# A change to a kernel

A Trainium2 kernel in Tile. Each change is traced through the code before it is run; then its result is given, and at the end why.

## The inputs

From the reference program:

~~~python
D_MODEL = 1024
BATCH = 1
SEQ = 1024
DEPTH = 2
GRID_W = 64
CTX_LEN = 256
HEAD_DIM = 64
A_Q_HEADS = 4
A_KV_HEADS = 2
B_Q_HEADS = 4
B_KV_HEADS = 2
WINDOW = 128
Q_BLOCK = 128
LRU_WIDTH = 512
LRU_BLOCKS = 8
CONV_W = 4
CONV_LEFT = CONV_W // 2
LRU_C = 8.0
D_FF = 4 * D_MODEL
ROPE_BASE = 10000.0
EPS = 1e-6
NEG_INF = -1e30
A_Q = A_Q_HEADS * HEAD_DIM
A_KV = A_KV_HEADS * HEAD_DIM
B_Q = B_Q_HEADS * HEAD_DIM
B_KV = B_KV_HEADS * HEAD_DIM
IN_WIDTHS = (A_Q, A_KV, A_KV, B_Q, B_KV, B_KV, LRU_WIDTH, LRU_WIDTH)
IN_WIDTH = sum(IN_WIDTHS)
MIX_WIDTH = A_Q + B_Q + LRU_WIDTH
kernel_name = 'hybrid_headgroup_diffusion_block'
_drawn_inputs = setup_inputs
def setup_inputs(seed: int = 0) -> dict:
    key = jax.random.key(seed)
    ks = jax.random.split(key, 24)
    def nrm(k, shape, scale):
        return jax.random.normal(k, shape, jnp.float32) * scale
    def gain(k, shape):
        return 1.0 + 0.05 * jax.random.normal(k, shape, jnp.float32)
    hb = LRU_WIDTH // LRU_BLOCKS
    s = jax.random.uniform(ks[19], (DEPTH, 2, LRU_WIDTH), jnp.float32, 0.9, 0.999) ** (1.0 / LRU_C)
    return {
        'x': nrm(ks[0], (BATCH, SEQ, D_MODEL), 1.0),
        'c': nrm(ks[1], (BATCH, D_MODEL), 1.0),
        'ctx': nrm(ks[2], (BATCH, CTX_LEN, D_MODEL), 1.0),
        'c_ctx': nrm(ks[3], (D_MODEL,), 1.0),
        'w_mod': nrm(ks[4], (DEPTH, D_MODEL, 6 * D_MODEL), 0.5 * D_MODEL ** -0.5),
        'b_mod': nrm(ks[5], (DEPTH, 6 * D_MODEL), 0.01),
        'g_pre_mix': gain(ks[6], (DEPTH, D_MODEL)),
        'g_post_mix': gain(ks[7], (DEPTH, D_MODEL)),
        'g_pre_mlp': gain(ks[8], (DEPTH, D_MODEL)),
        'g_post_mlp': gain(ks[9], (DEPTH, D_MODEL)),
        'w_in': nrm(ks[10], (DEPTH, D_MODEL, IN_WIDTH), D_MODEL ** -0.5),
        'g_q_a': gain(ks[11], (DEPTH, HEAD_DIM)),
        'g_k_a': gain(ks[12], (DEPTH, HEAD_DIM)),
        'sink_b': nrm(ks[13], (DEPTH, B_Q_HEADS), 0.5),
        'conv_w': nrm(ks[14], (DEPTH, CONV_W, LRU_WIDTH), CONV_W ** -0.5),
        'conv_b': nrm(ks[15], (DEPTH, LRU_WIDTH), 0.01),
        'lru_w_a': nrm(ks[16], (DEPTH, 2, LRU_BLOCKS, hb, hb), hb ** -0.5),
        'lru_b_a': nrm(ks[17], (DEPTH, 2, LRU_WIDTH), 0.01),
        'lru_w_i': nrm(ks[18], (DEPTH, 2, LRU_BLOCKS, hb, hb), hb ** -0.5),
        'lru_b_i': nrm(ks[20], (DEPTH, 2, LRU_WIDTH), 0.01),
        'lru_lambda': jnp.log(s) - jnp.log1p(-s),
        'w_out': nrm(ks[21], (DEPTH, MIX_WIDTH, D_MODEL), MIX_WIDTH ** -0.5),
        'w_mlp_in': nrm(ks[22], (DEPTH, D_MODEL, D_FF), D_MODEL ** -0.5),
        'w_mlp_out': nrm(ks[23], (DEPTH, D_FF, D_MODEL), D_FF ** -0.5),
    }
def setup_inputs(seed=0):
    import zlib
    import numpy as np
    out = dict(_drawn_inputs(seed))
    spreads = {}
    factors = {'g_post_mix': 2.797,
     'g_post_mlp': 2.69,
     'g_q_a': 8.0,
     'g_k_a': 8.0,
     'sink_b': 64.0,
     'conv_b': 3.991,
     'lru_b_a': 39.116,
     'lru_b_i': 8.0}
    for name, (base, spread) in spreads.items():
        noise = np.random.default_rng([zlib.crc32(name.encode()), seed]).standard_normal(out[name].shape)
        drawn = base * np.exp(spread * noise) if base else spread * noise
        out[name] = __import__('jax').numpy.asarray(drawn.astype(out[name].dtype))
    for name, factor in factors.items():
        out[name] = (out[name] * factor).astype(out[name].dtype)
    return out
~~~

## The kernel

This version passes the check below. Parts that the changes do not touch are left out, as marked.

~~~python
from contextlib import ExitStack
import numpy as np
import concourse.bass as bass
import concourse.tile as tile
from concourse import mybir
from concourse._compat import with_exitstack
F32 = mybir.dt.float32
F32R = mybir.dt.float32r
AF = mybir.ActivationFunctionType
ALU = mybir.AluOpType
AX = mybir.AxisListType
PSUM = bass.MemoryType.PSUM
DRAM = bass.MemoryType.DRAM
P = 128
DM = 1024
SEQ = 1024
CTX = 256
DEPTH = 2
KD = DM // P
DFF = 4096
NFF = DFF // P
GRID_W = 64
HD = 64
ROPE_BASE = 10000.0
EPS = 1e-6
NEG = -1e30
LN_HALF = float(np.log(0.5))
J = 4
QKC = ((6, "kb", False, 0), (4, "b0", False, 0), (5, "b1", False, 0),
       (2, "ka", True, 1), (0, "a0", True, 0), (1, "a1", True, 0))
XGR = (8, 9, 12, 10, 13, 11, 14, 15)
AHEAD = {"in": 2, "v": 2, "out": 2, "w1": 1, "w2": 1}
LO_DVE = ("in", "v")
SQ_POOL = (2, 5, 7)
PRE_POOL = (2, 4, 6)
TOK = (512, 512, 256)
CT = 2
XR0, GR0 = 8, 12
SHUF = [(i + 16) % 32 for i in range(32)]
@with_exitstack
def tile_hybrid_backbone(ctx: ExitStack, tc: tile.TileContext, x, ctxt, cc, w_mod, b_mod, gains,
                         w_in, w_v, gqk, sink, conv, lruw, lrub, lam, w_out, w1, w2,
                         cos, sin, bmask, ident, blk, sel, out):
    nc = tc.nc
    const = ctx.enter_context(tc.tile_pool(name="const", bufs=1))
    dram = ctx.enter_context(tc.tile_pool(name="scratch", bufs=1, space=DRAM))
    upool = ctx.enter_context(tc.tile_pool(name="u", bufs=49))
    cpool = ctx.enter_context(tc.tile_pool(name="c", bufs=24))
    ppool = ctx.enter_context(tc.tile_pool(name="p", bufs=19))
    rawp = ctx.enter_context(tc.tile_pool(name="raw", bufs=3))
    wsp = ctx.enter_context(tc.tile_pool(name="wsp", bufs=3))
    small = ctx.enter_context(tc.tile_pool(name="small", bufs=2))
    ps_mm = ctx.enter_context(tc.tile_pool(name="ps_mm", bufs=3, space=PSUM))
    ps_sc = ctx.enter_context(tc.tile_pool(name="ps_sc", bufs=4, space=PSUM))
    ps_pv = ctx.enter_context(tc.tile_pool(name="ps_pv", bufs=1, space=PSUM))
    vec = nc.vector
    gp = nc.gpsimd
    mm = nc.tensor.matmul
# ... lines 59 to 62 left out
    def act(out, in_, func, **kw):
        want = tset.get(func)
        if want is not None and want != win["set"]:
            ld = nc.scalar.preload_act_table_set(want)
            for i in win["ins"]:
                tc.add_manual_dep(ld.ins, i.name, nosync, reason="table set")
            win.update(set=want, load=ld.ins, ins=[])
        r = nc.scalar.activation(out, in_, func, **kw)
        if want is not None:
            tc.add_manual_dep(r.ins, win["load"].name, nosync, reason="table set")
            win["ins"].append(r.ins)
        return r
    def weave(a, b, na=1, nb=1):
        live = [(a, na), (b, nb)]
        while live:
            for it in list(live):
                for _ in range(it[1]):
                    try:
                        next(it[0])
                    except StopIteration:
                        live.remove(it)
                        break
                    yield
    def run(g):
        for _ in g:
            pass
    def f(ap):
        return ap.bitcast(F32)
    def utile(tt, dt=F32, name="ut"):
        if tt == CT:
            return cpool.tile([P, CTX], dt, tag="c", name=name + "c")
        return upool.tile([P, 512], dt, tag="u", name=name)
    def ptile(n=512, dt=F32, name="pt"):
        return ppool.tile([P, n], dt, tag="p", name=name)
    def mmtile(n=512, name="mmt"):
        return ps_mm.tile([P, n], F32, tag="mm", name=name)
    def sctile(n=512, name="sct"):
        return ps_sc.tile([P, n], F32, tag="sc", name=name)
    def load_const(src, shape, name):
        t = const.tile(shape, F32, name=name)
        nc.sync.dma_start(out=t, in_=src)
        return t
    cc_sb = load_const(cc, [P, KD, 2], "cc_sb")
    lam_sb = load_const(lam, [P, DEPTH * 2 * 4], "lam_sb")
    H, xt0, rs0 = {}, {}, {}
    def x_in(tt, k):
        if tt == CT:
            return ctxt[:, k, :]
        return x[:, k, 512 * tt:512 * tt + 512]
    def start_x(tt):
        xt0[tt] = [utile(tt, name="xt") for k in range(KD)]
        for k in range(KD):
            nc.sync.dma_start(out=xt0[tt][k], in_=x_in(tt, k))
    start_x(2)
    start_x(0)
    bm_sb = load_const(b_mod, [P, DEPTH, 48, 2], "bm_sb")
    g_sb = load_const(gains, [P, DEPTH, 4, KD], "g_sb")
    sel_sb = load_const(sel, [P, 2], "sel_sb")
    id_sb = load_const(ident, [P, P], "id_sb")
    blk_sb = load_const(blk, [P, P], "blk_sb")
    gqk_sb = load_const(gqk, [P, DEPTH, 2], "gqk_sb")
    sink_sb = load_const(sink, [P, DEPTH, 4], "sink_sb")
# ... lines 125 to 127 left out
    kc = const.tile([P, 3], F32, name="kc")
# ... lines 129 to 132 left out
    mean_sb = const.tile([P, P], F32, name="mean_sb")
    vec.memset(mean_sb, 1.0 / DM)
    ones_sb = const.tile([P, HD], F32, name="ones_sb")
    vec.memset(ones_sb, 1.0)
    scol = const.tile([P, KD, 32], F32, name="scol")
    gp.memset(scol, 0.0)
    csig = const.tile([P, KD, 2], F32, name="csig")
    act(csig, cc_sb, AF.Tanh, scale=0.5)
# ... lines 141 to 143 left out
    sp = const.tile([P, 6, nl], F32, name="sp")
    ab, th, e, z, z2, ser = (sp[:, i, :] for i in range(6))
    vec.tensor_scalar(ab, lam_sb, -1.0, None, ALU.mult)
    vec.tensor_tensor(ab, ab, lam_sb, ALU.max)
    act(th, ab, AF.Tanh, scale=1.0 / 32.0)
# ... lines 149 to 152 left out
    for _ in range(4):
# ... lines 154 to 164 left out
    nsp = const.tile([P, DEPTH, 2, 4], F32, name="nsp")
    vec.scalar_tensor_tensor(th, ser, 2.0, th, ALU.mult, ALU.add)
    vec.tensor_scalar(nsp.rearrange("p a b c -> p (a b c)"), th, -4.0, None, ALU.mult)
    def rstd_of(ps, n):
        l = ptile(n, name="rl")
        act(l, ps, AF.Ln, bias=c_eps)
        y0 = ptile(n, name="ry0")
        act(y0, l, AF.Exp, scale=-0.5)
        vec.scalar_tensor_tensor(l, ps, EPS, y0, ALU.add, ALU.mult)
        vec.scalar_tensor_tensor(l, l, -0.5, y0, ALU.mult, ALU.mult)
        vec.scalar_tensor_tensor(y0, l, 1.5, y0, ALU.add, ALU.mult)
        return y0
    def sum_squares(tiles, n, res):
        acc = [None, None]
        for k, t in enumerate(tiles):
            s = ptile(n, name="sq")
# ... lines 181 to 189 left out
        ps = mmtile(n, "ssq")
        mm(ps, mean_sb, acc[0], start=True, stop=True)
        res.append(rstd_of(ps, n))
        yield
    for tt in (2, 0):
        rs0[tt] = []
        run(sum_squares(xt0[tt], TOK[tt], rs0[tt]))
    lrubh = const.tile([P, DEPTH, 2, 2, 4], F32, name="lrubh")
    gp.tensor_scalar(lrubh, lrub_sb, 0.5, None, ALU.mult)
    sink8 = const.tile([P, DEPTH, 4], F32, name="sink8")
    gp.tensor_scalar(sink8, sink_sb, 8.0, None, ALU.mult)
    idr_sb = const.tile([P, P], F32R, name="idr_sb")
    vec.tensor_copy(idr_sb, id_sb)
    mc = const.tile([P, 4, P], F32R, name="mc")
    gp.memset(f(mc), 0.0)
    mods = [const.tile([P, 48, 2], F32, name=f"mods{l}") for l in range(DEPTH)]
    def mod_block(l, b, early=False):
        pg = mmtile(256, "pg")
        for hf in range(2):
            if early:
                raws = [upool.tile([P, 2, 256], F32, tag="u", name="rawe") for _ in range(2)]
                for i, r in enumerate(raws):
                    nc.sync.dma_start(out=r, in_=w_mod[l, b, hf, :, 2 * i:2 * i + 2, :])
                cols = [raws[k // 2][:, k % 2, :] for k in range(4)]
            else:
                raw = rawp.tile([P, 4, 256], F32, tag="raw", name="rawm")
                nc.sync.dma_start(out=raw, in_=w_mod[l, b, hf])
                cols = [raw[:, k, :] for k in range(4)]
            for k in range(4):
                mm(pg[32 * k:32 * k + 32, :], scol[:, 4 * hf + k, :], cols[k],
                   start=(hf == 0), stop=(hf == 1), skip_group_check=True)
        rs = ptile(256, name="rs")
        act(rs, pg, AF.Copy)
        pt = mmtile(4, "ptm")
        for i in range(2):
            mm(pt[:, 2 * i:2 * i + 2], rs[:, P * i:P * i + P], sel_sb, start=True, stop=True,
               skip_group_check=True)
        vec.tensor_tensor(mods[l][:, 2 * b:2 * b + 2, :], pt.rearrange("p (a b) -> p a b", a=2),
                          bm_sb[:, l, 2 * b:2 * b + 2, :], ALU.add)
    coef = [const.tile([P, 4, KD, 2], F32, name=f"coef{l}") for l in range(DEPTH)]
    def make_coef(l, j):
        which, gi, plus = ((1, 0, 1.0), (2, 1, 0.0), (4, 2, 1.0), (5, 3, 0.0))[j]
        for s in range(2):
            vec.scalar_tensor_tensor(coef[l][:, j, :, s], mods[l][:, 8 * which:8 * which + 8, s], plus,
                                     g_sb[:, l, gi, :], ALU.add, ALU.mult)
    def co(l, j, k, tt):
        s = 1 if tt == CT else 0
        return coef[l][:, j, k, s:s + 1]
    def shift(l, which, k, tt):
        s = 1 if tt == CT else 0
        return mods[l][:, 8 * which + k, s:s + 1]
    xs = [[dram.tile([P, TOK[tt]], F32, name=f"xs{tt}_{k}") for k in range(KD)] for tt in range(3)]
    plan = []
    for l in range(DEPTH):
        plan += [("in", l, c, 0) for c, *_ in QKC]
        plan += [("in", l, c, 0) for c in XGR]
        plan += [("v", l, 0, 0), ("v", l, 1, 0)]
        plan += [("in", l, c, 1) for c, *_ in QKC]
        plan += [("out", l, n, g) for g in range(2) for n in range(KD)]
        seq = [j for j in range(NFF)] + [j for j in range(J)]
        prev = None
        for i in range(len(seq) + 1):
            if i < len(seq):
                plan.append(("w1", l, seq[i], i))
            if i:
                plan.append(("w2", l, seq[i - 1], i - 1))
    wq = {"next": 0, "dma": None}
    wt = {}
    def issue_w():
        if wq["next"] >= len(plan):
            return
        kind, l, i, _ = key = plan[wq["next"]]
# ... lines 262 to 264 left out
        raw = rawp.tile(shape, F32, tag="raw", name="raw")
        wq["dma"] = nc.sync.dma_start(out=raw, in_=src).ins
        hi = wsp.tile(shape, F32R, tag="hi", name="whi")
        act(hi, raw, AF.Copy)
        lo = wsp.tile(shape, F32R, tag="lo", name="wlo")
        (vec if kind in LO_DVE else gp).tensor_tensor(lo, raw, f(hi), ALU.subtract)
        wt[key] = (hi, lo)
    def weight(*key):
        ahead = plan.index(key) + AHEAD[key[0]]
        while wq["next"] <= min(ahead, len(plan) - 1):
            issue_w()
        return wt.pop(key)
    def late(dma):
        if wq["dma"] is not None:
            tc.add_manual_dep(dma.ins, wq["dma"].name, nosync, reason="behind the weights")
    def dense(ps, w, xin):
        hi, lo = w
        n = len(xin)
        for k in range(n):
            xh, xl = xin[k]
            mm(ps, hi[:, k, :], xh, start=(k == 0), stop=False)
            mm(ps, hi[:, k, :], xl, start=False, stop=False)
            mm(ps, lo[:, k, :], xh, start=False, stop=(k == n - 1))
    def prenorm(l, j, which, tt, xt, dst, rstd=None):
        n = TOK[tt]
        if rstd is None:
            rstd = []
            yield from sum_squares(xt, n, rstd)
        rstd = rstd[0]
        h = dst[tt] = []
        for k in range(KD):
            hi = utile(tt, F32R, "hhi")
            lo = utile(tt, F32R, "hlo")
            if k in PRE_POOL:
                gp.tensor_tensor(xt[k], xt[k], rstd, ALU.mult)
                act(xt[k], xt[k], AF.Identity, scale=co(l, j, k, tt), bias=shift(l, which, k, tt))
                act(hi, xt[k], AF.Copy)
                gp.tensor_tensor(lo, xt[k], f(hi), ALU.subtract)
            else:
                vec.scalar_tensor_tensor(xt[k], xt[k], co(l, j, k, tt), rstd, ALU.mult, ALU.mult)
                act(hi, xt[k], AF.Identity, bias=shift(l, which, k, tt))
                vec.scalar_tensor_tensor(lo, xt[k], shift(l, which, k, tt), f(hi), ALU.add, ALU.subtract)
            h.append((hi, lo))
            yield
    def postnorm(l, j, tt, y, src, dst):
        n = TOK[tt]
        rstd = []
        yield from sum_squares(y, n, rstd)
        rstd = rstd[0]
        for k in range(KD):
            xr = ptile(n, name="xres")
            late(nc.sync.dma_start(out=xr, in_=src(tt, k)))
            gp.tensor_tensor(y[k], y[k], rstd, ALU.mult)
            vec.scalar_tensor_tensor(y[k], y[k], co(l, j, k, tt), xr, ALU.mult, ALU.add)
            if dst is not None:
                nc.sync.dma_start(out=dst(tt, k), in_=y[k])
            yield
    def x_scr(tt, k):
        return xs[tt][k]
    def x_out(tt, k):
        return out[:, k, 512 * tt:512 * tt + 512]
    for b in range(8):
        mod_block(0, b, early=True)
    make_coef(0, 0)
    for tt in (2, 0):
        run(prenorm(0, 0, 0, tt, xt0[tt], H, rs0[tt]))
    def first_chain():
        start_x(1)
        yield
        yield from prenorm(0, 0, 0, 1, xt0[1], H)
    chain_last = first_chain()
    for l in range(DEPTH):
        wc = l < DEPTH - 1
        order = (2, 0, 1)
        outs = order if wc else (0, 1)
        first, last = (2, 0), (1,)
        f_out = [t for t in first if t in outs]
        qd = {(nm, tt): dram.tile([P, TOK[tt]], F32, name=f"q{nm}_{l}_{tt}")
              for nm in ("a0", "a1", "ka", "b0", "b1", "kb", "g0", "g1", "g2", "g3") for tt in range(3)}
        modq = list(range(8, 24)) if l == 0 else []
        def inproj(chunk, tts, evac, rnd=0):
            w = weight("in", l, chunk, rnd)
            for tt in tts:
                ps = mmtile(TOK[tt], "zin")
                dense(ps, w, H[tt])
                evac(tt, ps)
                yield
            if modq:
                mod_block(0, modq.pop(0))
        XR, XC, HS, GR = {}, {}, {}, {}
        def lru(c):
            w = [conv_sb[:, l, c, j:j + 1] for j in range(4)]
            cb = conv_sb[:, l, c, 4:5]
            graw = ptile(name="graw").rearrange("p (g j) -> p g j", g=4)
            gp.memset(graw, 0.0)
            for b in range(2):
                late(nc.sync.dma_start(out=graw[64 * b:64 * b + 64, :, 64 * b:64 * b + 64], in_=lruw[l, c, b]))
# ... lines 362 to 388 left out
            for d in range(2):
# ... lines 390 to 424 left out
                for tt in tts:
# ... lines 426 to 432 left out
                        h = utile(tt, name="hs")
# ... lines 434 to 436 left out
                    else:
# ... lines 438 to 440 left out
                        if tt in outs:
                            hs = HS[c, tt]
                            gp.tensor_tensor(hs, hs, h, ALU.add)
                            gp.tensor_tensor(hs, hs, GR[c, tt], ALU.mult)
                            nc.sync.dma_start(out=qd[f"g{c}", tt], in_=hs)
                    yield
        def qk_evac(nm, norm, gcol):
            def go(tt, ps):
                n = TOK[tt]
                zc = ptile(n, name="zc")
                act(zc, ps, AF.Copy)
                if norm:
                    sq = ptile(n, name="zsq")
                    act(sq, zc, AF.Square)
                    pn = sctile(n, "zn")
                    mm(pn, blk_sb, sq, start=True, stop=True)
                    rstd = rstd_of(pn, n)
                    vec.scalar_tensor_tensor(zc, zc, gqk_sb[:, l, gcol:gcol + 1], rstd, ALU.mult, ALU.mult)
                if tt != CT:
                    sh = ptile(n, name="zsh")
                    vec.stream_shuffle(sh, zc, SHUF)
                    tb = ptile(n, name="tcos")
                    late(nc.sync.dma_start(out=tb, in_=cos[:, 512 * tt:512 * tt + 512]))
                    gp.tensor_tensor(zc, zc, tb, ALU.mult)
                    tb = ptile(n, name="tsin")
                    late(nc.sync.dma_start(out=tb, in_=sin[:, 512 * tt:512 * tt + 512]))
                    gp.tensor_tensor(sh, sh, tb, ALU.mult)
                    vec.tensor_tensor(zc, zc, sh, ALU.add)
                nc.sync.dma_start(out=qd[nm, tt], in_=zc)
            return go
        def xr_evac(c):
            def go(tt, ps):
                t = utile(tt, name="xr")
                act(t, ps, AF.Copy)
                XR[c, tt] = t
            return go
        def gr_evac(c):
            def go(tt, ps):
                t = ptile(TOK[tt], name="gl")
                act(t, ps, AF.Copy)
                GR[c, tt] = t
            return go
        def qk_proj(tts, rnd, which):
            for i in which:
                chunk, nm, norm, gcol = QKC[i]
                yield from inproj(chunk, [t for t in tts if nm[0] == "k" or t in outs],
                                  qk_evac(nm, norm, gcol), rnd)
        def xg_proj(chunks):
            for c in chunks:
                if c < GR0:
                    yield from inproj(c, order, xr_evac(c - XR0))
                else:
                    yield from inproj(c, outs, gr_evac(c - GR0))
        V = {}
        def v_proj():
            wv = [weight("v", l, hf, 0) for hf in range(2)]
            for tt in order:
                for s in range(0, TOK[tt], 256):
                    vt = upool.tile([P, 2, 256], F32, tag="u", name="vt")
                    for i in range(2):
                        o = s + P * i
                        ps = mmtile(256, "vps")
                        for k in range(KD):
                            whi, wlo = wv[k // 4]
                            hh, hl = H[tt][k]
                            mm(ps, hh[:, o:o + P], whi[:, k % 4, :], start=(k == 0), stop=False)
                            mm(ps, hh[:, o:o + P], wlo[:, k % 4, :], start=False, stop=False)
                            mm(ps, hl[:, o:o + P], whi[:, k % 4, :], start=False, stop=(k == KD - 1))
                        act(vt[:, i, :], ps, AF.Copy)
                        V[tt, o // P] = vt[:, i, :]
                        yield
        feat = {tt: [None] * 8 for tt in outs}
        def split(tt, t):
            hi = utile(tt, F32R, "fhi")
            act(hi, t, AF.Copy)
            lo = utile(tt, F32R, "flo")
            gp.tensor_tensor(lo, t, f(hi), ALU.subtract)
            return hi, lo
        KS = {}
        def kstacks(br):
            for tt in order:
                n = TOK[tt]
                kf = ptile(n, name="kf")
                nc.sync.dma_start(out=kf, in_=qd["k" + br, tt])
                for g in range(2):
                    own = slice(64 * g, 64 * g + 64)
                    oth = slice(64 - 64 * g, 128 - 64 * g)
                    kh = utile(tt, F32R, "kh")
                    kl = utile(tt, F32R, "kl")
                    vec.tensor_copy(kh[own], kf[own])
                    act(kh[oth], kf[own], AF.Copy)
                    vec.tensor_tensor(kl[0:64], kf[own], f(kh[own]), ALU.subtract)
                    gp.memset(f(kl[64:65]), -1.0)
                    KS[br, g, tt] = kh, kl
                    yield
        def attend_prep(tt, g, br, slot, res):
# ... lines 537 to 541 left out
            QS, QM = [], []
# ... lines 543 to 556 left out
            mx = small.tile([P, 2, 4, 4], F32, tag="mx", name="mx")
# ... lines 558 to 594 left out
            for qc in range(nq):
                mm(pm[:, P * qc:P * qc + P], mc[:, qc, :], idr_sb, start=True, stop=True,
                   skip_group_check=True)
            for h in range(2):
                o = 64 * slot + 32 * h
                act(QM[h][64:65, :], pm[o:o + 1, :], AF.Copy)
            res.append((QS, QM))
            yield
        def attend_units(tt, g, br, res):
            QS, QM = res[0]
            n = TOK[tt]
            sinkd = br == "b"
            local = sinkd and tt != CT
            units = [(CT, 0, 0, n), (CT, 1, 0, n)]
            if tt != CT:
                for b in range(8):
                    if br == "a":
                        units.append((b // 4, b % 4, 0, n))
                    else:
# ... lines 614 to 617 left out
            pv = ps_pv.tile([P, n], F32, tag="pv", name="pv")
            pacc = [None, None]
            prob = {}
            def scores(ui):
                kt, j, q0, q1 = units[ui]
                w = q1 - q0
                kh, kl = KS[br, g, kt]
                for h in range(2):
                    ps = sctile(w, "sc")
                    mm(ps, kh[:, P * j:P * j + P], QS[h][:, q0:q1], start=True, stop=False)
                    mm(ps, kl[0:65, P * j:P * j + P], QM[h][0:65, q0:q1], start=False, stop=True)
                    pt = ptile(w, name="prob")
                    act(pt, ps, AF.Exp, scale=0.125)
                    if local and kt != CT:
                        b = 4 * kt + j
                        for qb, step in ((b - 1, 1), (b + 1, -1)):
                            o = P * (qb - 4 * tt) - q0
                            if 0 <= o < w:
                                gp.affine_select(pt[:, o:o + P], pt[:, o:o + P], pattern=[[step, P]],
                                                 compare_op=ALU.is_ge, fill=0.0, base=0,
                                                 channel_multiplier=-step)
                    prob[ui, h] = pt
            def values(ui):
                kt, j, q0, q1 = units[ui]
                vcol = (0 if br == "a" else P) + HD * g
                for h in range(2):
                    pt = prob.pop((ui, h))
                    mm(pv[64 * h:64 * h + 64, q0:q1], V[kt, j][:, vcol:vcol + HD], pt,
                       start=(ui == 0), stop=(ui == len(units) - 1), skip_group_check=True)
                    if ui == 0:
                        pacc[h] = pt
                    else:
                        (gp if h == 0 else vec).tensor_tensor(pacc[h][:, q0:q1], pacc[h][:, q0:q1], pt,
                                                              ALU.add)
            scores(0)
            yield
            for ui in range(len(units)):
                if ui + 1 < len(units):
                    scores(ui + 1)
                values(ui)
                yield
            if sinkd:
                for h in range(2):
                    ex = ptile(n, name="ex")
                    act(ex[0:1, :], f(QM[h][64:65, :]), AF.Exp, scale=-0.125,
                        bias=sink_sb[64:65, l, 2 * g + h:2 * g + h + 1])
                    vec.tensor_tensor(pacc[h][0:1, :], pacc[h][0:1, :], ex[0:1, :], ALU.add)
            den = mmtile(n, "den")
            for h in range(2):
                mm(den[64 * h:64 * h + 64, :], ones_sb, pacc[h], start=True, stop=True,
                   skip_group_check=True)
            lg = ptile(n, name="lg")
            act(lg, den, AF.Ln)
            act(lg, lg, AF.Exp, scale=-1.0)
            w_ = ptile(n, name="w_")
            vec.scalar_tensor_tensor(w_, den, -1.0, lg, ALU.mult, ALU.mult)
            vec.scalar_tensor_tensor(lg, w_, 2.0, lg, ALU.add, ALU.mult)
            vec.tensor_tensor(lg, pv, lg, ALU.mult)
            feat[tt][(0 if br == "a" else 2) + g] = split(tt, lg)
            yield
        preps = {}
        slots = {}
        def prep_gen(job):
            slots[job] = len(slots) % 2
            preps[job] = []
            yield from attend_prep(*job, slots[job], preps[job])
        def attention(jobs, nxt):
            jobs = list(jobs)
            for i, job in enumerate(jobs):
                if job not in preps:
                    yield from prep_gen(job)
                follow = jobs[i + 1] if i + 1 < len(jobs) else nxt
                u = attend_units(*job, preps[job])
                if follow is not None:
                    yield from weave(u, prep_gen(follow), 2, 1)
                else:
                    yield from u
        H2 = {}
        def out_proj(grp, gi):
            for tt in grp:
                for c in range(4):
                    t = ptile(TOK[tt], name="fc")
                    nc.sync.dma_start(out=t, in_=qd[f"g{c}", tt])
                    feat[tt][4 + c] = split(tt, t)
                    yield
            Y[gi] = {tt: [] for tt in grp}
            for nchunk in range(KD):
                w = weight("out", l, nchunk, gi)
                for tt in grp:
                    ps = mmtile(TOK[tt], "yps")
                    dense(ps, w, feat[tt])
                    y = utile(tt, name="y")
                    act(y, ps, AF.Copy)
                    Y[gi][tt].append(y)
                    yield
        def mid_chain(grp, gi):
            for tt in grp:
                src = x_in if l == 0 else x_scr
                yield from postnorm(l, 1, tt, Y[gi][tt], src, x_scr)
                yield from prenorm(l, 2, 3, tt, Y[gi][tt], H2)
        Y = {}
        run(weave(qk_proj(first, 0, range(6)), chain_last, 1, 2))
        run(xg_proj(XGR[0:3]))
        for c in range(3):
            run(weave(lru(c), xg_proj(XGR[3 + 2 * c:5 + 2 * c]), 3, 1))
        def tail_proj():
            yield from v_proj()
            yield from qk_proj(last, 1, range(3))
        run(weave(lru(3), tail_proj(), 2, 1))
        jb = [(tt, g, "b") for tt in outs for g in range(2)]
        ja = [(tt, g, "a") for tt in outs for g in range(2)]
        def a_proj():
            yield from qk_proj(last, 1, range(3, 6))
            yield from kstacks("a")
        run(kstacks("b"))
        run(weave(attention(jb, ja[0]), a_proj(), 3, 1))
        while modq:
            mod_block(0, modq.pop(0))
        if l == 0:
            for j in range(1, 4):
                make_coef(0, j)
        run(attention(ja[:-2], ja[-2]))
        run(weave(attention(ja[-2:], None), out_proj(f_out, 0), 1, 1))
        run(weave(out_proj(last, 1), mid_chain(f_out, 0), 1, 3))
        chain_mid = mid_chain(last, 1)
        ACC = {tt: [None] * KD for tt in outs}
        modq1 = list(range(24)) if l == 0 else []
        def mlp1(tt, w):
            n = TOK[tt]
            ps = mmtile(n, "m1")
            dense(ps, w, H2[tt])
            r = ptile(n, name="relu")
            act(r, ps, AF.Relu)
            gp.tensor_tensor(r, r, r, ALU.mult)
            hi = ptile(n, F32R, "h1hi")
            act(hi, r, AF.Copy)
            lo = ptile(n, F32R, "h1lo")
            vec.tensor_tensor(lo, r, f(hi), ALU.subtract)
            return hi, lo
# ... lines 757 to 771 left out
        Hn = {}
        def end_chain(tts, l=l, wc=wc, ACC=ACC, Hn=Hn):
            for tt in tts:
                yield from postnorm(l, 3, tt, ACC[tt], x_scr, x_scr if wc else x_out)
                if wc:
                    yield from prenorm(l + 1, 0, 0, tt, ACC[tt], Hn)
        allt = f_out + list(last)
        steps = [(j, j, tt, tt == f_out[0]) for j in range(J) for tt in f_out]
        steps += [(j, j, tt, tt == allt[0]) for j in range(J, NFF) for tt in allt]
        nfirst = len(steps)
        steps += [(j, NFF + j, tt, True) for j in range(J) for tt in last]
        def mlp():
            W1, W2 = None, None
            done = None
            for i in range(len(steps) + 1):
                if i < len(steps):
                    j, idx, tt, fresh = steps[i]
                    if fresh:
                        W1 = weight("w1", l, j, idx)
                    h1 = mlp1(tt, W1)
                if done is not None:
                    pj, pidx, ptt, pfresh, ph1 = done
                    if pfresh:
                        W2 = weight("w2", l, pj, pidx)
                    mlp2(ptt, ph1, W2)
                    if modq1 and pfresh:
                        mod_block(1, modq1.pop(0))
                        if not modq1:
                            for jj in range(4):
                                make_coef(1, jj)
                yield i
                if i < len(steps):
                    done = (j, idx, tt, fresh, h1)
        g = mlp()
        npre = J * len(f_out)
        def take(gen, count):
            for _ in range(count):
                try:
                    next(gen)
                except StopIteration:
                    return
                yield
        run(weave(take(g, npre), chain_mid, 1, 4 if wc else 8))
        run(take(g, nfirst + 1 - npre))
        run(weave(g, end_chain(f_out), 1, 12))
        chain_last = end_chain(last)
        if not wc:
            run(chain_last)
        H = Hn
def _pack(inp):
    A = np.ascontiguousarray
    def feat_major(a):
        return A(a.T.reshape(KD, P, -1).transpose(1, 0, 2))
    def vec_cols(a):
        return a.reshape(DEPTH, -1, P).transpose(2, 0, 1)
# ... lines 827 to 858 left out
    f4 = np.float32
# ... lines 860 to 882 left out
_ORDER = ["x", "ctxt", "cc", "w_mod", "b_mod", "gains", "w_in", "w_v", "gqk", "sink", "conv", "lruw",
          "lrub", "lam", "w_out", "w1", "w2", "cos", "sin", "bmask", "ident", "blk", "sel"]
def kernel(**inputs):
# ... lines 886 to 890 left out
    for name in _ORDER:
        a = arrs[name]
        feeds[f"in_{name}"] = a
        args.append(nc.dram_tensor(f"in_{name}", a.shape, F32, kind="ExternalInput").ap())
    o = nc.dram_tensor("out_0", (P, KD, SEQ), F32, kind="ExternalOutput").ap()
# ... lines 896 to 901 left out
~~~

## The check

Each version is built for the chip and then run in the instruction-level simulator with its race detector on. The run must end, and the outputs must be finite and agree with the reference within bounds. A version can fail by a data race, a semaphore race, a deadlock, NaN or inf, wrong values, a read of memory that it has not written, or a refusal by the build. The simulator fills memory that was never written with NaN and refuses most reads of bytes that still belong to an earlier tile. Tile gives a tile its slot at its first write; tiles of one tag take their slots in the order in which the code first writes them, while other ready work may be reordered; a deadlock over slots is found when the kernel is built.

## Change 1, to the kernel above

~~~diff
--- before.py
+++ after.py
@@ -25,9 +25,9 @@
 EPS = 1e-6
 NEG = -1e30
 LN_HALF = float(np.log(0.5))
-J = 4
-QKC = ((6, "kb", False, 0), (4, "b0", False, 0), (5, "b1", False, 0),
-       (2, "ka", True, 1), (0, "a0", True, 0), (1, "a1", True, 0))
+J = 6
+QKC = ((2, "ka", True, 1), (6, "kb", False, 0), (0, "a0", True, 0), (1, "a1", True, 0),
+       (4, "b0", False, 0), (5, "b1", False, 0))
 XGR = (8, 9, 12, 10, 13, 11, 14, 15)
 AHEAD = {"in": 2, "v": 2, "out": 2, "w1": 1, "w2": 1}
 LO_DVE = ("in", "v")
@@ -44,7 +44,7 @@
     nc = tc.nc
     const = ctx.enter_context(tc.tile_pool(name="const", bufs=1))
     dram = ctx.enter_context(tc.tile_pool(name="scratch", bufs=1, space=DRAM))
-    upool = ctx.enter_context(tc.tile_pool(name="u", bufs=49))
+    upool = ctx.enter_context(tc.tile_pool(name="u", bufs=48))
     cpool = ctx.enter_context(tc.tile_pool(name="c", bufs=24))
     ppool = ctx.enter_context(tc.tile_pool(name="p", bufs=19))
     rawp = ctx.enter_context(tc.tile_pool(name="raw", bufs=3))
@@ -72,17 +72,20 @@
             tc.add_manual_dep(r.ins, win["load"].name, nosync, reason="table set")
             win["ins"].append(r.ins)
         return r
-    def weave(a, b, na=1, nb=1):
-        live = [(a, na), (b, nb)]
+    def weave(*pairs):
+        live = [[g, rate, 0.0] for g, rate in pairs]
         while live:
-            for it in list(live):
-                for _ in range(it[1]):
-                    try:
-                        next(it[0])
-                    except StopIteration:
-                        live.remove(it)
-                        break
-                    yield
+            it = min(live, key=lambda v: v[2])
+            it[2] += 1.0 / it[1]
+            try:
+                next(it[0])
+            except StopIteration:
+                live.remove(it)
+                continue
+            yield
+    def chain(*gens):
+        for g in gens:
+            yield from g
     def run(g):
         for _ in g:
             pass
@@ -218,20 +221,26 @@
             for k in range(4):
                 mm(pg[32 * k:32 * k + 32, :], scol[:, 4 * hf + k, :], cols[k],
                    start=(hf == 0), stop=(hf == 1), skip_group_check=True)
-        rs = ptile(256, name="rs")
+        mod_finish()
+        rs = small.tile([P, 256], F32, tag="rs", name="rs")
         act(rs, pg, AF.Copy)
-        pt = mmtile(4, "ptm")
-        for i in range(2):
-            mm(pt[:, 2 * i:2 * i + 2], rs[:, P * i:P * i + P], sel_sb, start=True, stop=True,
-               skip_group_check=True)
-        vec.tensor_tensor(mods[l][:, 2 * b:2 * b + 2, :], pt.rearrange("p (a b) -> p a b", a=2),
-                          bm_sb[:, l, 2 * b:2 * b + 2, :], ALU.add)
+        modp.append((l, b, rs))
+    modp = []
+    def mod_finish():
+        while modp:
+            l, b, rs = modp.pop()
+            pt = mmtile(4, "ptm")
+            for i in range(2):
+                mm(pt[:, 2 * i:2 * i + 2], rs[:, P * i:P * i + P], sel_sb, start=True, stop=True,
+                   skip_group_check=True)
+            vec.tensor_tensor(mods[l][:, 2 * b:2 * b + 2, :], pt.rearrange("p (a b) -> p a b", a=2),
+                              bm_sb[:, l, 2 * b:2 * b + 2, :], ALU.add)
     coef = [const.tile([P, 4, KD, 2], F32, name=f"coef{l}") for l in range(DEPTH)]
-    def make_coef(l, j):
+    def make_coef(l, j, k0=0, k1=KD):
         which, gi, plus = ((1, 0, 1.0), (2, 1, 0.0), (4, 2, 1.0), (5, 3, 0.0))[j]
         for s in range(2):
-            vec.scalar_tensor_tensor(coef[l][:, j, :, s], mods[l][:, 8 * which:8 * which + 8, s], plus,
-                                     g_sb[:, l, gi, :], ALU.add, ALU.mult)
+            vec.scalar_tensor_tensor(coef[l][:, j, k0:k1, s], mods[l][:, 8 * which + k0:8 * which + k1, s], plus,
+                                     g_sb[:, l, gi, k0:k1], ALU.add, ALU.mult)
     def co(l, j, k, tt):
         s = 1 if tt == CT else 0
         return coef[l][:, j, k, s:s + 1]
@@ -246,8 +255,7 @@
         plan += [("v", l, 0, 0), ("v", l, 1, 0)]
         plan += [("in", l, c, 1) for c, *_ in QKC]
         plan += [("out", l, n, g) for g in range(2) for n in range(KD)]
-        seq = [j for j in range(NFF)] + [j for j in range(J)]
-        prev = None
+        seq = list(range(NFF)) + list(range(J)) * (2 if l < DEPTH - 1 else 1)
         for i in range(len(seq) + 1):
             if i < len(seq):
                 plan.append(("w1", l, seq[i], i))
@@ -323,11 +331,17 @@
         return xs[tt][k]
     def x_out(tt, k):
         return out[:, k, 512 * tt:512 * tt + 512]
-    for b in range(8):
+    pre0 = [prenorm(0, 0, 0, tt, xt0[tt], H, rs0[tt]) for tt in (2, 0)]
+    for b in range(4):
         mod_block(0, b, early=True)
-    make_coef(0, 0)
-    for tt in (2, 0):
-        run(prenorm(0, 0, 0, tt, xt0[tt], H, rs0[tt]))
+        mod_block(0, 4 + b, early=True)
+        mod_finish()
+        make_coef(0, 0, 2 * b, 2 * b + 2)
+        for pg in pre0:
+            next(pg)
+            next(pg)
+    for pg in pre0:
+        run(pg)
     def first_chain():
         start_x(1)
         yield
@@ -337,17 +351,24 @@
         wc = l < DEPTH - 1
         order = (2, 0, 1)
         outs = order if wc else (0, 1)
-        first, last = (2, 0), (1,)
-        f_out = [t for t in first if t in outs]
+        first = (0,)
+        last = (2, 1) if wc else (1,)
         qd = {(nm, tt): dram.tile([P, TOK[tt]], F32, name=f"q{nm}_{l}_{tt}")
-              for nm in ("a0", "a1", "ka", "b0", "b1", "kb", "g0", "g1", "g2", "g3") for tt in range(3)}
+              for nm in ("a0", "a1", "ka", "b0", "b1", "kb", "f0", "f1", "f2", "f3", "f4", "f5", "f6", "f7") for tt in range(3)}
         modq = list(range(8, 24)) if l == 0 else []
+        pend = []
+        def flush(q):
+            while q:
+                q.pop(0)()
         def inproj(chunk, tts, evac, rnd=0):
             w = weight("in", l, chunk, rnd)
             for tt in tts:
                 ps = mmtile(TOK[tt], "zin")
                 dense(ps, w, H[tt])
-                evac(tt, ps)
+                rest = evac(tt, ps)
+                flush(pend)
+                if rest is not None:
+                    pend.append(rest)
                 yield
             if modq:
                 mod_block(0, modq.pop(0))
@@ -442,31 +463,33 @@
                             hs = HS[c, tt]
                             gp.tensor_tensor(hs, hs, h, ALU.add)
                             gp.tensor_tensor(hs, hs, GR[c, tt], ALU.mult)
-                            nc.sync.dma_start(out=qd[f"g{c}", tt], in_=hs)
+                            nc.sync.dma_start(out=qd[f"f{4 + c}", tt], in_=hs)
                     yield
         def qk_evac(nm, norm, gcol):
             def go(tt, ps):
                 n = TOK[tt]
                 zc = ptile(n, name="zc")
                 act(zc, ps, AF.Copy)
-                if norm:
-                    sq = ptile(n, name="zsq")
-                    act(sq, zc, AF.Square)
-                    pn = sctile(n, "zn")
-                    mm(pn, blk_sb, sq, start=True, stop=True)
-                    rstd = rstd_of(pn, n)
-                    vec.scalar_tensor_tensor(zc, zc, gqk_sb[:, l, gcol:gcol + 1], rstd, ALU.mult, ALU.mult)
-                if tt != CT:
-                    sh = ptile(n, name="zsh")
-                    vec.stream_shuffle(sh, zc, SHUF)
-                    tb = ptile(n, name="tcos")
-                    late(nc.sync.dma_start(out=tb, in_=cos[:, 512 * tt:512 * tt + 512]))
-                    gp.tensor_tensor(zc, zc, tb, ALU.mult)
-                    tb = ptile(n, name="tsin")
-                    late(nc.sync.dma_start(out=tb, in_=sin[:, 512 * tt:512 * tt + 512]))
-                    gp.tensor_tensor(sh, sh, tb, ALU.mult)
-                    vec.tensor_tensor(zc, zc, sh, ALU.add)
-                nc.sync.dma_start(out=qd[nm, tt], in_=zc)
+                def rest():
+                    if norm:
+                        sq = ptile(n, name="zsq")
+                        act(sq, zc, AF.Square)
+                        pn = sctile(n, "zn")
+                        mm(pn, blk_sb, sq, start=True, stop=True)
+                        rstd = rstd_of(pn, n)
+                        vec.scalar_tensor_tensor(zc, zc, gqk_sb[:, l, gcol:gcol + 1], rstd, ALU.mult, ALU.mult)
+                    if tt != CT:
+                        sh = ptile(n, name="zsh")
+                        vec.stream_shuffle(sh, zc, SHUF)
+                        tb = ptile(n, name="tcos")
+                        late(nc.sync.dma_start(out=tb, in_=cos[:, 512 * tt:512 * tt + 512]))
+                        gp.tensor_tensor(zc, zc, tb, ALU.mult)
+                        tb = ptile(n, name="tsin")
+                        late(nc.sync.dma_start(out=tb, in_=sin[:, 512 * tt:512 * tt + 512]))
+                        gp.tensor_tensor(sh, sh, tb, ALU.mult)
+                        vec.tensor_tensor(zc, zc, sh, ALU.add)
+                    nc.sync.dma_start(out=qd[nm, tt], in_=zc)
+                return rest
             return go
         def xr_evac(c):
             def go(tt, ps):
@@ -485,6 +508,7 @@
                 chunk, nm, norm, gcol = QKC[i]
                 yield from inproj(chunk, [t for t in tts if nm[0] == "k" or t in outs],
                                   qk_evac(nm, norm, gcol), rnd)
+            flush(pend)
         def xg_proj(chunks):
             for c in chunks:
                 if c < GR0:
@@ -510,11 +534,11 @@
                         V[tt, o // P] = vt[:, i, :]
                         yield
         feat = {tt: [None] * 8 for tt in outs}
-        def split(tt, t):
+        def split(tt, t, eng):
             hi = utile(tt, F32R, "fhi")
             act(hi, t, AF.Copy)
             lo = utile(tt, F32R, "flo")
-            gp.tensor_tensor(lo, t, f(hi), ALU.subtract)
+            eng.tensor_tensor(lo, t, f(hi), ALU.subtract)
             return hi, lo
         KS = {}
         def kstacks(br):
@@ -600,7 +624,7 @@
                 act(QM[h][64:65, :], pm[o:o + 1, :], AF.Copy)
             res.append((QS, QM))
             yield
-        def attend_units(tt, g, br, res):
+        def attend_units(tt, g, br, res, spill):
             QS, QM = res[0]
             n = TOK[tt]
             sinkd = br == "b"
@@ -654,52 +678,65 @@
             for ui in range(len(units)):
                 if ui + 1 < len(units):
                     scores(ui + 1)
+                if ui == 1:
+                    flush(afin)
                 values(ui)
                 yield
-            if sinkd:
+            flush(afin)
+            pvs = ptile(n, name="pvs")
+            act(pvs, pv, AF.Copy)
+            def finish():
+                if sinkd:
+                    for h in range(2):
+                        ex = ptile(n, name="ex")
+                        act(ex[0:1, :], f(QM[h][64:65, :]), AF.Exp, scale=-0.125,
+                            bias=sink_sb[64:65, l, 2 * g + h:2 * g + h + 1])
+                        vec.tensor_tensor(pacc[h][0:1, :], pacc[h][0:1, :], ex[0:1, :], ALU.add)
+                den = mmtile(n, "den")
                 for h in range(2):
-                    ex = ptile(n, name="ex")
-                    act(ex[0:1, :], f(QM[h][64:65, :]), AF.Exp, scale=-0.125,
-                        bias=sink_sb[64:65, l, 2 * g + h:2 * g + h + 1])
-                    vec.tensor_tensor(pacc[h][0:1, :], pacc[h][0:1, :], ex[0:1, :], ALU.add)
-            den = mmtile(n, "den")
-            for h in range(2):
-                mm(den[64 * h:64 * h + 64, :], ones_sb, pacc[h], start=True, stop=True,
-                   skip_group_check=True)
-            lg = ptile(n, name="lg")
-            act(lg, den, AF.Ln)
-            act(lg, lg, AF.Exp, scale=-1.0)
-            w_ = ptile(n, name="w_")
-            vec.scalar_tensor_tensor(w_, den, -1.0, lg, ALU.mult, ALU.mult)
-            vec.scalar_tensor_tensor(lg, w_, 2.0, lg, ALU.add, ALU.mult)
-            vec.tensor_tensor(lg, pv, lg, ALU.mult)
-            feat[tt][(0 if br == "a" else 2) + g] = split(tt, lg)
-            yield
+                    mm(den[64 * h:64 * h + 64, :], ones_sb, pacc[h], start=True, stop=True,
+                       skip_group_check=True)
+                lg = ptile(n, name="lg")
+                act(lg, den, AF.Ln)
+                act(lg, lg, AF.Exp, scale=-1.0)
+                w_ = ptile(n, name="w_")
+                vec.scalar_tensor_tensor(w_, den, -1.0, lg, ALU.mult, ALU.mult)
+                vec.scalar_tensor_tensor(lg, w_, 2.0, lg, ALU.add, ALU.mult)
+                vec.tensor_tensor(pvs, pvs, lg, ALU.mult)
+                fi = (0 if br == "a" else 2) + g
+                if spill:
+                    nc.sync.dma_start(out=qd[f"f{fi}", tt], in_=pvs)
+                else:
+                    feat[tt][fi] = split(tt, pvs, vec)
+            afin.append(finish)
+        afin = []
         preps = {}
         slots = {}
         def prep_gen(job):
             slots[job] = len(slots) % 2
             preps[job] = []
             yield from attend_prep(*job, slots[job], preps[job])
-        def attention(jobs, nxt):
-            jobs = list(jobs)
+        def attention(jobs, nxt=None, keep=()):
             for i, job in enumerate(jobs):
                 if job not in preps:
                     yield from prep_gen(job)
                 follow = jobs[i + 1] if i + 1 < len(jobs) else nxt
-                u = attend_units(*job, preps[job])
+                u = attend_units(*job, preps[job], job not in keep)
                 if follow is not None:
-                    yield from weave(u, prep_gen(follow), 2, 1)
+                    yield from weave((u, 2), (prep_gen(follow), 1))
                 else:
                     yield from u
+            if nxt is None:
+                flush(afin)
         H2 = {}
         def out_proj(grp, gi):
             for tt in grp:
-                for c in range(4):
-                    t = ptile(TOK[tt], name="fc")
-                    nc.sync.dma_start(out=t, in_=qd[f"g{c}", tt])
-                    feat[tt][4 + c] = split(tt, t)
-                    yield
+                for c in (4, 5, 6, 7, 0, 1, 2, 3):
+                    if feat[tt][c] is None:
+                        t = ptile(TOK[tt], name="fc")
+                        nc.sync.dma_start(out=t, in_=qd[f"f{c}", tt])
+                        feat[tt][c] = split(tt, t, gp if c % 2 else vec)
+                        yield
             Y[gi] = {tt: [] for tt in grp}
             for nchunk in range(KD):
                 w = weight("out", l, nchunk, gi)
@@ -716,29 +753,32 @@
                 yield from postnorm(l, 1, tt, Y[gi][tt], src, x_scr)
                 yield from prenorm(l, 2, 3, tt, Y[gi][tt], H2)
         Y = {}
-        run(weave(qk_proj(first, 0, range(6)), chain_last, 1, 2))
+        run(weave((qk_proj((2, 0), 0, range(6)), 1), (chain_last, 2)))
         run(xg_proj(XGR[0:3]))
         for c in range(3):
-            run(weave(lru(c), xg_proj(XGR[3 + 2 * c:5 + 2 * c]), 3, 1))
+            run(weave((lru(c), 3), (xg_proj(XGR[3 + 2 * c:5 + 2 * c]), 1)))
+        jf = [(tt, g, br) for br in "ab" for tt in outs if tt != 1 for g in range(2)]
+        jl = [(1, g, br) for br in "ba" for g in range(2)]
         def tail_proj():
             yield from v_proj()
-            yield from qk_proj(last, 1, range(3))
-        run(weave(lru(3), tail_proj(), 2, 1))
-        jb = [(tt, g, "b") for tt in outs for g in range(2)]
-        ja = [(tt, g, "a") for tt in outs for g in range(2)]
-        def a_proj():
-            yield from qk_proj(last, 1, range(3, 6))
+            yield from qk_proj((1,), 1, (0, 1))
             yield from kstacks("a")
-        run(kstacks("b"))
-        run(weave(attention(jb, ja[0]), a_proj(), 3, 1))
+        run(weave((lru(3), 2), (tail_proj(), 1)))
+        def b_proj():
+            yield from kstacks("b")
+            yield from qk_proj((1,), 1, range(2, 6))
+        run(weave((attention(jf, jl[0]), 3), (b_proj(), 1)))
         while modq:
             mod_block(0, modq.pop(0))
+        mod_finish()
         if l == 0:
             for j in range(1, 4):
                 make_coef(0, j)
-        run(attention(ja[:-2], ja[-2]))
-        run(weave(attention(ja[-2:], None), out_proj(f_out, 0), 1, 1))
-        run(weave(out_proj(last, 1), mid_chain(f_out, 0), 1, 3))
+        def last_part():
+            yield from weave((attention(jl[:2], jl[2]), 1), (kstacks("a"), 1))
+            yield from attention(jl[2:], None, jl[-1:])
+            yield from out_proj(last, 1)
+        run(weave((last_part(), 1), (chain(out_proj(first, 0), mid_chain(first, 0)), 1)))
         chain_mid = mid_chain(last, 1)
         ACC = {tt: [None] * KD for tt in outs}
         modq1 = list(range(24)) if l == 0 else []
@@ -775,11 +815,12 @@
                 yield from postnorm(l, 3, tt, ACC[tt], x_scr, x_scr if wc else x_out)
                 if wc:
                     yield from prenorm(l + 1, 0, 0, tt, ACC[tt], Hn)
-        allt = f_out + list(last)
-        steps = [(j, j, tt, tt == f_out[0]) for j in range(J) for tt in f_out]
+        allt = first + last
+        steps = [(j, j, 0, True) for j in range(J)]
         steps += [(j, j, tt, tt == allt[0]) for j in range(J, NFF) for tt in allt]
         nfirst = len(steps)
-        steps += [(j, NFF + j, tt, True) for j in range(J) for tt in last]
+        for i, tt in enumerate(last):
+            steps += [(j, NFF + J * i + j, tt, True) for j in range(J)]
         def mlp():
             W1, W2 = None, None
             done = None
@@ -797,13 +838,14 @@
                     if modq1 and pfresh:
                         mod_block(1, modq1.pop(0))
                         if not modq1:
+                            mod_finish()
                             for jj in range(4):
                                 make_coef(1, jj)
                 yield i
                 if i < len(steps):
                     done = (j, idx, tt, fresh, h1)
         g = mlp()
-        npre = J * len(f_out)
+        npre = J
         def take(gen, count):
             for _ in range(count):
                 try:
@@ -811,10 +853,14 @@
                 except StopIteration:
                     return
                 yield
-        run(weave(take(g, npre), chain_mid, 1, 4 if wc else 8))
+        run(weave((take(g, npre), 1), (chain_mid, 6)))
         run(take(g, nfirst + 1 - npre))
-        run(weave(g, end_chain(f_out), 1, 12))
-        chain_last = end_chain(last)
+        side = end_chain(first)
+        for tt in last[:-1]:
+            run(weave((take(g, J), 1), (side, 6)))
+            side = end_chain((tt,))
+        run(weave((g, 1), (side, 6)))
+        chain_last = end_chain(last[-1:])
         if not wc:
             run(chain_last)
         H = Hn
~~~

### Trace

1. The hunks in order:
- `J` goes from 4 to 6 and `QKC` is reordered, so weight keys and plan order move.
- Tag `u` drops from 49 to 48 slots.
- `weave` takes (generator, rate) pairs, and `chain` is new.
- `mod_block` puts `rs` in `small` and defers its second half to `mod_finish`. `make_coef` takes a k range.
- `plan` repeats the first J chunks twice in layer 0.
- The layer-0 prenorm is interleaved with the modulation.
- The token groups become `first=(0,)` and `last=(2,1)` or `(1,)`. DRAM tiles f0..f7 replace g0..g3.
- `qk_evac` returns a deferred `rest`, kept in `pend`.
- Attention defers `finish` in `afin`, copies `pv` to `pvs`, and spills to `qd["f.."]`.
- The order of jobs, `kstacks`, out-projection and MLP steps changes.

2. Space. Tag `u` loses one [P,512] F32 tile, 2048 bytes per partition. `rs` adds 2 slots of 256*4 = 2048 bytes to `small`. The net is 0, and PSUM stays at 3+4+1 = 8 banks.

3. Does `make_coef(0, 0, 2*b, 2*b+2)` read mods that nobody wrote? It reads columns 8+2b and 9+2b, which block 4+b writes at `2 * b:2 * b + 2` with b replaced by 4+b. `mod_finish()` precedes it. The shift for k=2b and 2b+1 comes from block b. Two `next` calls per pass over four passes give k=0..7, and `rs0` supplies rstd, so no earlier yield shifts the count. Closed.

4. Are later blocks finished before use? Blocks 8..23 end with `while modq:` and then `mod_finish()`, ahead of `make_coef(0, j)`. Layer 1's 24 blocks are popped in layer 0's MLP, over 6+26 fresh steps before `end_chain` starts, with `mod_finish()` ahead of `make_coef(1, jj)`. That holds.

5. Weight order. Round 1 in the plan is ka,kb,a0,a1,b0,b1. `tail_proj` takes indices (0,1) and `b_proj` takes range(2,6), which agrees. In the out phase, `out_proj(first, 0)` ends at its 16th next (8 splits, 8 chunks), while `last_part` has four attention jobs before its first out weight. So group 0 is drained first. For the MLP, the layer-0 indices NFF+6*0+j and NFF+6*1+j match the positions in `seq`. Layer 1 has one repeat and one token group in `last`.

6. MLP lag. Six nexts cover i=0..5. Then `nfirst + 1 - npre` nexts end at i=nfirst, whose `mlp2` handles step nfirst-1, so ACC[0] is complete before `end_chain(first)`. The next J nexts finish the CT steps before `end_chain((2,))`. H2 for `last` is built by `chain_mid`, which is run out before step 6. The inside of `mlp2` is left out.

7. `pend`: `rest` for the last chunk runs at the `flush(pend)` ending `qk_proj`. `kstacks("a")` follows `qk_proj((1,), 1, (0, 1))`, so ka is written for all three token groups. kb also precedes `kstacks("b")`.

8. Is `KS["b"]` filled before the b jobs? `kstacks("b")` takes 6 nexts at rate 1 against 3, about 18 attention nexts. In layer 1 the prep of the first b job is woven into the second a job, and before that the first a job has 6 prep yields, then 11 yields (scores(0), then 10 units) woven with the 6 prep yields of the second, already 23. Filled in time. The prep of jl[0]=(1,0,"b") needs b0 of token group 1. Its `rest` is flushed at the 10th next of `b_proj`, near attention next 27. Before the last jf job there are 11+11+8 = 30 yields plus preps. The write is coded first.

9. Does `out_proj(first, 0)` read f3 before its write is coded? The last jf job is (0,1,"b"), fi=3, and its `finish` stays in `afin` until `if ui == 1:` of jl[0], the third next of its units. The inner 2:1 weave runs u, prep, u, u, so this is attention next 4. The 1:1 weave with `kstacks("a")` makes that `last_part` next 7. The read order is `(4, 5, 6, 7, 0, 1, 2, 3)`, so f3 is chain next 8. The write is coded first, and Tile tracks the DRAM tile dependency. f2 was flushed one job earlier, and f4..f7 come from `lru`.

10. Feature 1 of job (1,1,"a") is kept and never spilled. `if nxt is None: flush(afin)` sets `feat[1][1]` before `out_proj(last, 1)`, and the `is None` test skips its DMA. The other `last` jobs have been flushed by then.

11. `pv` has one buffer. `act(pvs, pv, AF.Copy)` is coded after the last `values` and before the next job's `pv` is written. `vec.tensor_tensor(pvs, pvs, lg, ...)` is all SBUF, and the `vec`/`gp` choice in `split` reads SBUF only. Legal operands.

12. Can tag `u` deadlock with 48 slots? In the MLP: H2 16+16 and, if `mlp2` keeps ACC in this tag, 8+8 give exactly 48. It fits. With attention and `b_proj`: H[1] 16, V 5, KS a 8, KS b 8, total 37. If prep uses four `u` tiles a job (the lines are left out), 45.

13. The tight place is the start of `last_part`: V 5, KS b 8, new KS a 8, feat[0] 16, perhaps QS/QM 8, giving 45, and y would raise this to 53. Does y3 wait for ever? The scores of jl[0] need `p` slots, and those coded before the 17th chain next precede the postnorm's `sq` tiles. By `last_part` next 17 there are about 11 attention nexts, about 7 of the units, which includes scores(6). Two QS tiles can therefore be released, y3 and y4 land, `mm` slots turn over, y7's dense runs and feat[0]'s 16 slots come free. No cycle is shown.

14. Tag `c` in `out_proj(last, 1)`, layer 0: feat[2] 16 plus Y 8 is 24 of 24, with K stacks already dead. Tag `p` at the `finish` flush: old pacc 2, pvs 1, six prob tiles, then ex, lg, w_, about 13 of 19. What prep holds is not printed.

15. Weighing. No printed line gives a missing write, wrong index or illegal operand. The riskiest access is the f3 read in `out_proj`, closed by `flush(afin)` at `ui == 1` one step earlier. The remaining risk is a slot deadlock in `u` or `p` around `last_part` or inside the unseen `lru` and `attend_prep`. The forecast is a pass.

Verdict before the run: it passes the check (chance of passing: 69 in 100).

### Result

The version passed the check.

## Why change 1 passed

A near version deadlocked:

~~~text
DeadlockException: Deadlock detected!
Tile yc_5650 (needed by I-5651, InstActivation from kernel.py::70) is waiting for a slot of tag 'c' of pool 'c' (bufs=24); all of that tag's slots are held by fhic_4957, fhic_4971, fhic_4989, fhic_5001, fhic_5019, fhic_5033, fhic_5072, fhic_5084, floc_4959, floc_4973, floc_4991, floc_5003, floc_5021, floc_5035, floc_5074, floc_5086, khc_4963, khc_4993, klc_4964, klc_4994, yc_5294, yc_5374, yc_5454, yc_5538.
Tile sc_6044 (needed by I-6045, InstMatmult from kernel.py::652) is waiting for a slot of tag 'sc' (without tag= or offset=, a tile's tag is its name) of pool 'ps_sc' (bufs=4); all of that tag's slots are held by sc_6002, sc_6007, sc_6029, sc_6034.
[cut]
~~~

From that version to this one (the hunks that bear on the fault; 5 others are left out):

~~~diff
--- before.py
+++ after.py
@@ -353,6 +352,6 @@
         order = (2, 0, 1)
         outs = order if wc else (0, 1)
-        first, last = (2, 0), (1,)
-        f_out = [t for t in first if t in outs]
+        first = (0,)
+        last = (2, 1) if wc else (1,)
         qd = {(nm, tt): dram.tile([P, TOK[tt]], F32, name=f"q{nm}_{l}_{tt}")
               for nm in ("a0", "a1", "ka", "b0", "b1", "kb", "f0", "f1", "f2", "f3", "f4", "f5", "f6", "f7") for tt in range(3)}
@@ -780,5 +779,5 @@
             yield from attention(jl[2:], None, jl[-1:])
             yield from out_proj(last, 1)
-        run(weave((last_part(), 1), (chain(out_proj(f_out, 0), mid_chain(f_out, 0)), 1)))
+        run(weave((last_part(), 1), (chain(out_proj(first, 0), mid_chain(first, 0)), 1)))
         chain_mid = mid_chain(last, 1)
         ACC = {tt: [None] * KD for tt in outs}
~~~

The easiest place to break was tag `c`, 24 slots, when the context group is projected out in layer 0. `out_proj` keeps 16 `fhi`/`flo` tiles alive until the eighth chunk's `dense`, while seven `y` tiles accumulate for `mid_chain` (the eighth is first written after that `dense`): 23 of 24, with no room for K stacks.

`last = (2, 1) if wc else (1,)` places that work in `out_proj(last, 1)`, coded after `yield from attention(jl[2:], None, jl[-1:])`, so the context K stacks have had their last read.

The near version used `first, last = (2, 0), (1,)` and wove `chain(out_proj(f_out, 0), mid_chain(f_out, 0))` with `last_part()`, which reruns `kstacks("a")`. Its message counts 16 `fhic`/`floc`, 2 `khc`, 2 `klc` and 4 `yc`: 24 held. The projection needs 23 by itself, and these four K tiles raise the demand to 27. The ids place those K tiles among the splits, so they are likely branch a's. Their last readers are the later `jl[2:]` scores. The message also shows a score tile waiting for `sc`; the links joining both waits are cut, likely through tag `p`.

The deciding rule comes from the check and the message: slots are given at first write, in code order within a tag, and the build finds the cycle. No program existed, so nothing reached a chip.

The trace in hindsight. The forecast was right. Step 14 decided it: "feat[2] 16 plus Y 8 is 24 of 24, with K stacks already dead" (one tile too many, since the eighth `y` is first written after the features' last read) is the margin whose loss the near message shows, although step 15 ranked the f3 read as riskier. Recounted, the 2048 bytes in step 2 are the two `rs` slots of 256*4 = 1024 bytes together. Steps 12 and 13 guessed the `u` tiles of `attend_prep`, step 12 the tag of ACC, step 8 the local block units, and step 14 left part of tag `p` open; those lines are not printed. The pass settles the doubts about slot deadlock in `u`, `p` and `c` and about `KS["b"]` at build time, and about f3 for the simulator. Nothing here was run on a chip.

To carry over. When a change moves a token group's projection beside attention work, add up that group's own slot tag over everything alive at once, K stacks included, and check that the last reader of each held tile is coded before the tile that needs its slot, or else, as in step 13, that this reader does not itself wait for that tile or for work behind it.
